# A change to a kernel

A Trainium2 kernel in Tile. Each change is traced through the code before it is run; then its result is given, and at the end why.

## The inputs

From the reference program:

~~~python
D_MODEL = 1024
BATCH = 1
SEQ = 2048
DEPTH = 1
D_MIX = D_MODEL
MLA_HEADS = 8
MLA_NOPE = 64
MLA_ROPE = 32
MLA_V = 64
MLA_Q_RANK = 256
MLA_KV_RANK = 128
MLA_WIDTH = MLA_HEADS * MLA_V
HG_HEADS = 4
HG_EXPAND = 128
HG_WIDTH = D_MIX - MLA_WIDTH
HG_HEAD_V = HG_WIDTH // HG_HEADS
HG_FDIM = HG_HEADS * HG_EXPAND
HG_CHUNK = 64
Q_BLOCK = 128
ROPE_THETA = 10000.0
EPS = 1e-6
IN_SPLITS = (MLA_Q_RANK, MLA_KV_RANK, MLA_ROPE, MLA_WIDTH,
             HG_FDIM, HG_FDIM, HG_WIDTH, HG_WIDTH)
D_IN = MLA_Q_RANK + MLA_KV_RANK + MLA_ROPE + MLA_WIDTH + 2 * HG_FDIM + 2 * HG_WIDTH
kernel_name = "hybrid_mla_hgrn2_parallel_heads"
_drawn_inputs = setup_inputs
def setup_inputs(seed: int = 0) -> dict:
    key = jax.random.key(seed)
    ks = jax.random.split(key, 12)
    nrm = jax.random.normal
    x = nrm(ks[0], (BATCH, SEQ, D_MODEL), jnp.float32)
    start = jax.random.randint(ks[1], (BATCH, 1), 0, 1024, dtype=jnp.int32)
    positions = (start + jnp.arange(SEQ, dtype=jnp.int32)[None, :]).astype(jnp.int32)
    ln_g = 1.0 + 0.02 * nrm(ks[2], (DEPTH, D_MODEL), jnp.float32)
    w_in = nrm(ks[3], (DEPTH, D_MODEL, D_IN), jnp.float32) * D_MODEL ** -0.5
    q_a_norm_g = 1.0 + 0.02 * nrm(ks[4], (DEPTH, MLA_Q_RANK), jnp.float32)
    w_q_b = nrm(ks[5], (DEPTH, MLA_Q_RANK, MLA_HEADS * (MLA_NOPE + MLA_ROPE)), jnp.float32) * MLA_Q_RANK ** -0.5
    kv_a_norm_g = 1.0 + 0.02 * nrm(ks[6], (DEPTH, MLA_KV_RANK), jnp.float32)
    w_kv_b = nrm(ks[7], (DEPTH, MLA_KV_RANK, MLA_HEADS * (MLA_NOPE + MLA_V)), jnp.float32) * MLA_KV_RANK ** -0.5
    hg_lower_bounds = nrm(ks[8], (DEPTH + 1, HG_FDIM), jnp.float32)
    hg_norm_g = 1.0 + 0.02 * nrm(ks[9], (DEPTH, HG_WIDTH), jnp.float32)
    w_out = nrm(ks[10], (DEPTH, D_MIX, D_MODEL), jnp.float32) * D_MIX ** -0.5
    final_norm_g = 1.0 + 0.02 * nrm(ks[11], (D_MODEL,), jnp.float32)
    return {"x": x, "positions": positions, "ln_g": ln_g, "w_in": w_in,
            "q_a_norm_g": q_a_norm_g, "w_q_b": w_q_b, "kv_a_norm_g": kv_a_norm_g,
            "w_kv_b": w_kv_b, "hg_lower_bounds": hg_lower_bounds, "hg_norm_g": hg_norm_g,
            "w_out": w_out, "final_norm_g": final_norm_g}
def setup_inputs(seed=0):
    import zlib
    import numpy as np
    out = dict(_drawn_inputs(seed))
    spreads = {}
    factors = {'ln_g': 4.877,
     'q_a_norm_g': 8.0,
     'kv_a_norm_g': 8.0,
     'hg_norm_g': 7.487,
     'final_norm_g': 2.827}
    for name, (base, spread) in spreads.items():
        noise = np.random.default_rng([zlib.crc32(name.encode()), seed]).standard_normal(out[name].shape)
        drawn = base * np.exp(spread * noise) if base else spread * noise
        out[name] = __import__('jax').numpy.asarray(drawn.astype(out[name].dtype))
    for name, factor in factors.items():
        out[name] = (out[name] * factor).astype(out[name].dtype)
    return out
~~~

## The kernel

This version passes the check below.

~~~python
import math
from contextlib import ExitStack
import numpy as np
import concourse.bass as bass
import concourse.tile as tile
from concourse import mybir
from concourse._compat import with_exitstack
F32 = mybir.dt.float32
F32R = mybir.dt.float32r
I32 = mybir.dt.int32
U8 = mybir.dt.uint8
BF16 = mybir.dt.bfloat16
AF = mybir.ActivationFunctionType
ALU = mybir.AluOpType
AX = mybir.AxisListType
S = 2048
D = 1024
KT = D // 128
NBLK = S // 128
NCHK = S // 512
QR, KVR, RP, NOPE, VD = 256, 128, 32, 64, 64
HEADS = 8
O_KV, O_ROPE, O_GATE, O_HQ, O_HF, O_V, O_GH = 256, 384, 416, 928, 1440, 1952, 2464
EPS = 1e-6
LEVELS = (4, 8, 16, 32, 64)
ORDER = (0, 1, 2, 3, 4, 5, 6, 7)
FIRST0 = [(0, ("v", 1)), (0, ("q", 1)), (0, ("k", 2))]
FIRST1 = [(0, ("v", 2))]
FIRST2 = [(0, ("k", 3)), (0, ("v", 3))]
LO = 1
GT = 3
KB = 1
MAGIC = 12582912.0
TWO_PI = 2.0 * math.pi
C1 = 6.28125
C2 = math.floor((TWO_PI - C1) * 2.0 ** 18) / 2.0 ** 18
C3 = TWO_PI - C1 - C2
PI_LO = 3.1415925
def level_masks():
    s = np.arange(128)[:, None]
    t = np.arange(128)[None, :]
    m = np.zeros((128, 128 + 4 * 64), np.float32)
    m[:, 0:128] = (s // 4 == t // 4) & (s <= t)
    for i, b in enumerate(LEVELS[:-1]):
        m[:, 128 + 64 * i:192 + 64 * i] = (s // (2 * b) == t[:, :64] // b) & ((s // b) % 2 == 0)
    return m
@with_exitstack
def hybrid_kernel(ctx: ExitStack, tc: tile.TileContext, x, positions, ln_g, w_in, q_a_norm_g, w_q_b,
                  kv_a_norm_g, w_kv_b, hg_lower_bounds, hg_norm_g, w_out, final_norm_g,
                  c_ident, c_masks, c_inv, out):
    nc = tc.nc
    V, A, G, PE, DMA = nc.vector, nc.scalar, nc.gpsimd, nc.tensor, nc.sync
    def f32(ap):
        return ap.bitcast(F32)
    def mm3(ps, l_hi, l_lo, r_hi, r_lo, start, stop):
        PE.matmul(ps, l_hi, r_hi, start=start, stop=False)
        PE.matmul(ps, l_hi, r_lo, start=False, stop=False)
        PE.matmul(ps, l_lo, r_hi, start=False, stop=stop)
    def rms_scale(pool, ssq, n, dim, tag):
        r = pool.tile([128, n], F32, tag=tag, name=tag)
        G.tensor_scalar(out=r, in0=ssq, scalar1=1.0 / dim, scalar2=EPS, op0=ALU.mult, op1=ALU.add)
        r2 = pool.tile([128, n], F32, tag=tag + "p", name=tag + "p")
        G.tensor_tensor(r2, r, neghalf[:, :n], ALU.pow)
        return r2
    ps = ctx.enter_context(tc.tile_pool(name="ps", bufs=1, space=bass.MemoryType.PSUM))
    dram = ctx.enter_context(tc.tile_pool(name="dram", bufs=1, space=bass.MemoryType.DRAM))
    const = ctx.enter_context(tc.tile_pool(name="const", bufs=1))
    small = ctx.enter_context(tc.tile_pool(name="small", bufs=4))
    def bank(tag, bufs, shape=(128, 512)):
        return ps.tile(list(shape), F32, tag=tag, bufs=bufs, name="ps_" + tag)
    def mmb(shape=(128, 512)):
        return bank("mm", 3, shape)
    def tpb(shape=(128, 512)):
        return bank("tp", 3, shape)
    latq_d = dram.tile([QR, S], F32, name="latq_d")
    latkv_d = dram.tile([KVR, S], F32, name="latkv_d")
    gate_d = dram.tile([S, HEADS * VD], F32, name="gate_d")
    y_d = [dram.tile([D, 512], F32, name=f"y_d{i}") for i in range(NCHK)]
    kpe_d = dram.tile([2 * RP, S], F32, name="kpe_d")
    cs_d = dram.tile([2 * RP, S], F32, name="cs_d")
    ones = const.tile([128, 1], F32, name="ones")
    G.memset(ones, 1.0)
    ident = const.tile([128, 128], F32, name="ident")
    DMA.dma_start(ident, c_ident)
    masks = const.tile([128, 384], U8, name="masks")
    neghalf = const.tile([128, 8], F32, name="neghalf")
    G.memset(neghalf, -0.5)
    lng = const.tile([128, KT], F32, name="lng")
    DMA.dma_start(lng, ln_g.rearrange("(k p) -> p k", p=128))
    cosT = const.tile([128, NBLK, 16], F32, name="cosT")
    sinT = const.tile([128, NBLK, 16], F32, name="sinT")
    kr = const.tile([128, NBLK, 32], F32, name="kr")
    p1 = ExitStack()
    p1r = ExitStack()
    hp_ = p1.enter_context(tc.tile_pool(name="hp", bufs=2, side="left"))
    wp = p1.enter_context(tc.tile_pool(name="wp", bufs=10, side="left"))
    st = p1.enter_context(tc.tile_pool(name="st", bufs=2, side="left"))
    raw = p1r.enter_context(tc.tile_pool(name="raw", bufs=1, side="right"))
    hg = p1r.enter_context(tc.tile_pool(name="hg", bufs=1, side="right"))
    mk32 = st.tile([128, 384], F32, tag="lo", bufs=LO, name="lo")
    DMA.dma_start(mk32, c_masks)
    V.tensor_copy(masks, mk32)
    lbr = hg.tile([128, 2, 4], F32, name="lbr")
    DMA.dma_start(lbr, hg_lower_bounds.rearrange("l (h p) -> p l h", p=128))
    lbm = hg.tile([128, 4], F32, name="lbm")
    V.tensor_tensor(lbm, lbr[:, 0], lbr[:, 1], ALU.max)
    lbe = hg.tile([128, 2, 4], F32, name="lbe")
    for l in range(2):
        V.tensor_tensor(lbe[:, l], lbr[:, l], lbm, ALU.subtract)
    A.activation(lbe, lbe, AF.Exp)
    lbs = hg.tile([128, 4], F32, name="lbs")
    V.tensor_tensor(lbs, lbe[:, 0], lbe[:, 1], ALU.add)
    V.reciprocal(lbs, lbs)
    lb = hg.tile([128, 4], F32, name="lb")
    V.tensor_tensor(lb, lbe[:, 0], lbs, ALU.mult)
    oml = hg.tile([128, 4], F32, name="oml")
    V.tensor_scalar(out=oml, in0=lb, scalar1=-1.0, scalar2=1.0, op0=ALU.mult, op1=ALU.add)
    at_buf = [hg.tile([128, 512], F32, name=f"at{i}") for i in range(2)]
    kd_buf = [hg.tile([128, 512], F32, name=f"kd{i}") for i in range(4)]
    for t in at_buf + kd_buf:
        G.memset(t, 0.0)
    cnt = {"at": 0, "kd": 0}
    def rot(name, bufs):
        t = bufs[cnt[name] % len(bufs)]
        cnt[name] += 1
        return t
    state = [None] * 4
    def merge(*lists):
        keyed = []
        for li, l in enumerate(lists):
            keyed += [((i + 0.5) / len(l), li, f) for i, f in enumerate(l)]
        for _, _, f in sorted(keyed, key=lambda t: t[:2]):
            f()
    def load_h(c):
        h = {}
        def block(b):
            if b == 0:
                h["hi"] = hp_.tile([128, KT, 512], F32R, tag="hh", name="hh")
                h["lo"] = hp_.tile([128, KT, 512], F32R, tag="hl", name="hl")
            r0 = c * 512 + b * 128
            spare = {2: "rv", 3: "rv", 4: "rg", 5: "rg"}.get(r0 // 128)
            if spare:
                if b % 2 == 0:
                    h["x2"] = raw.tile([128, 2, D], F32, tag=spare, name=spare)
                xt = h["x2"][:, b % 2]
            else:
                xt = st.tile([128, D], F32, tag="xt", name="xt")
            DMA.dma_start(xt, x[r0:r0 + 128, :])
            ssq = small.tile([128, 1], F32, tag="ssq", name="ssq")
            junk = st.tile([128, D], BF16, tag="junk", bufs=1, name="junk")
            A.activation(junk, xt, AF.Square, accum_out=ssq)
            rs = rms_scale(small, ssq, 1, D, "rx")
            V.tensor_scalar(out=xt, in0=xt, scalar1=rs, scalar2=None, op0=ALU.mult)
            for q in range(2):
                tp = tpb((128, 4, 128))
                for i in range(4):
                    k = q * 4 + i
                    PE.transpose(tp[:, i], xt[:, k * 128:(k + 1) * 128], ident)
                dst = (slice(None), slice(q * 4, q * 4 + 4), slice(b * 128, (b + 1) * 128))
                A.copy(h["hi"][dst], tp)
                V.tensor_tensor(h["lo"][dst], tp, f32(h["hi"][dst]), ALU.subtract)
        return h, [lambda b=b: block(b) for b in range(4)]
    def load_w(cols, tiles):
        width = sum(w for _, w in cols)
        def pair(k2):
            wr = hg.tile([128, 2, width], F32, tag="wr", bufs=3, name="wr")
            o = 0
            for c0, w in cols:
                DMA.dma_start(wr[:, :, o:o + w],
                              w_in[k2 * 256:(k2 + 1) * 256, c0:c0 + w].rearrange("(k p) n -> p k n", p=128))
                o += w
            for j in range(2):
                k = 2 * k2 + j
                wt = wp.tile([128, 2, width], F32R, tag="w", name="w")
                A.activation(wt[:, 0], wr[:, j], AF.Copy, scale=lng[:, k:k + 1])
                V.scalar_tensor_tensor(out=wt[:, 1], in0=wr[:, j], scalar=lng[:, k:k + 1], in1=f32(wt[:, 0]),
                                       op0=ALU.mult, op1=ALU.subtract)
                tiles.append(wt)
        for k2 in range(KT // 2):
            pair(k2)
    def feat_major(w, m, h):
        p = mmb()
        for k in range(KT):
            sl = slice(m * 128, (m + 1) * 128)
            mm3(p, w[k][:, 0, sl], w[k][:, 1, sl], h["hi"][:, k], h["lo"][:, k], k == 0, k == KT - 1)
        return p
    def tok_major(p, w, h, b):
        sl = slice(b * 128, (b + 1) * 128)
        for k in range(KT):
            mm3(p, h["hi"][:, k, sl], h["lo"][:, k, sl], w[k][:, 0], w[k][:, 1], k == 0, k == KT - 1)
    def lat_q(half, h):
        w, cur = [], {}
        def block(c, b):
            gb = half * 8 + c * 4 + b
            if b % 2 == 0:
                cur["lts"] = []
            p = mmb((128, 288))
            tok_major(p, w, h[c], b)
            lt = hg.tile([128, QR], F32, tag="lt", bufs=3, name="lt")
            ssq = small.tile([128, 1], F32, tag="ssq", name="ssq")
            V.tensor_copy(lt, p[:, 0:QR])
            A.copy(kr[:, gb], p[:, QR:288])
            junk = st.tile([128, QR], BF16, tag="junk", bufs=1, name="junk")
            A.activation(junk, lt, AF.Square, accum_out=ssq)
            rs = rms_scale(small, ssq, 1, QR, "rq")
            V.tensor_scalar(out=lt, in0=lt, scalar1=rs, scalar2=None, op0=ALU.mult)
            cur["lts"].append(lt)
        def flush(c, b):
            tp = tpb((128, 2, 256))
            for j in range(2):
                for k in range(2):
                    PE.transpose(tp[:, k, j * 128:(j + 1) * 128], cur["old"][j][:, k * 128:(k + 1) * 128], ident)
            lo = st.tile([128, 2, 256], F32, tag="lo", bufs=LO, name="lo")
            A.copy(lo, tp)
            t0 = half * 1024 + c * 512 + (b // 2) * 256
            DMA.dma_start(latq_d[:, t0:t0 + 256].rearrange("(k p) t -> p k t", p=128), lo)
        def step(n):
            if n < 8:
                block(n // 4, n % 4)
            if n % 2 == 0 and n >= 2:
                flush((n - 2) // 4, (n - 2) % 4)
            if n < 8 and n % 2 == 1:
                cur["old"] = cur["lts"]
        def rope():
            b0 = half * 8
            t1 = st.tile([128, 8, 16], F32, tag="gt", bufs=GT, name="gt")
            t2 = st.tile([128, 8, 16], F32, tag="gt", bufs=GT, name="gt")
            t3 = st.tile([128, 8, 16], F32, tag="gt", bufs=GT, name="gt")
            k1, k2 = kr[:, b0:b0 + 8, 0:16], kr[:, b0:b0 + 8, 16:32]
            cs, sn = cosT[:, b0:b0 + 8], sinT[:, b0:b0 + 8]
            G.tensor_tensor(t1, k2, sn, ALU.mult)
            G.tensor_tensor(t2, k1, sn, ALU.mult)
            G.tensor_tensor(t3, k1, cs, ALU.mult)
            G.tensor_tensor(k1, t3, t1, ALU.subtract)
            G.tensor_tensor(t3, k2, cs, ALU.mult)
            G.tensor_tensor(k2, t3, t2, ALU.add)
        def kpe():
            for c in range(2):
                tp = tpb()
                for i in range(4):
                    PE.transpose(tp[0:32, i * 128:(i + 1) * 128], kr[:, half * 8 + c * 4 + i], ident)
                lo = st.tile([32, 512], F32, tag="lo", bufs=LO, name="lo")
                A.copy(lo, tp[0:32])
                t0 = half * 1024 + c * 512
                DMA.dma_start(kpe_d[:, t0:t0 + 512].rearrange("(r p) t -> p r t", r=2),
                              lo.unsqueeze(1).broadcast_to([32, 2, 512]))
        return ([lambda: load_w([(0, QR), (O_ROPE, RP)], w)] + [lambda n=n: step(n) for n in range(9)] + [rope, kpe])
    def gate_out(src, gb, g0, width):
        DMA.dma_start(gate_d[gb * 128:(gb + 1) * 128, g0:g0 + width], src[:, :width])
    def lat_kv(half, h):
        w, cur = [], {}
        def block(c, b):
            gb = half * 8 + c * 4 + b
            p = mmb((128, 312))
            tok_major(p, w, h[c], b)
            gt = st.tile([128, 328], F32, tag="gt", bufs=GT, name="gt")
            A.copy(gt[:, 0:312], p)
            gate_out(gt[:, 128:312], gb, 0, 184)
            ssq = small.tile([128, 1], F32, tag="ssq", name="ssq")
            junk = st.tile([128, KVR], BF16, tag="junk", bufs=1, name="junk")
            A.activation(junk, gt[:, 0:128], AF.Square, accum_out=ssq)
            rs = rms_scale(small, ssq, 1, KVR, "rq")
            if b == 0:
                cur["lt"] = st.tile([128, 4, KVR], F32, tag="lk", bufs=1, name="lk")
            V.tensor_scalar(out=cur["lt"][:, b], in0=gt[:, 0:128], scalar1=rs, scalar2=None, op0=ALU.mult)
            if b == 3:
                cur["old"] = cur["lt"]
        def flush(c):
            tp = tpb()
            for b in range(4):
                PE.transpose(tp[:, b * 128:(b + 1) * 128], cur["old"][:, b], ident)
            lo = st.tile([128, 512], F32, tag="lo", bufs=LO, name="lo")
            A.copy(lo, tp)
            t0 = half * 1024 + c * 512
            DMA.dma_start(latkv_d[:, t0:t0 + 512], lo)
        items = [lambda: load_w([(O_KV, KVR), (O_GATE, 184)], w)]
        for n in range(8):
            items.append(lambda n=n: block(n // 4, n % 4))
            if n == 4:
                items.append(lambda: flush(0))
        items.append(lambda: flush(1))
        return items
    def gates(half, h):
        w = []
        def block(c, b):
            gb = half * 8 + c * 4 + b
            p = mmb((128, 328))
            tok_major(p, w, h[c], b)
            gt = st.tile([128, 328], F32, tag="gt", bufs=GT, name="gt")
            V.tensor_copy(gt, p)
            gate_out(gt, gb, 184, 328)
        return [lambda: load_w([(O_GATE + 184, 328)], w)] + [lambda n=n: block(n // 4, n % 4) for n in range(8)]
    def hg_proj(hp2, h):
        r = {}
        items = []
        def alloc():
            r["f"] = raw.tile([128, 2, 1024], F32, tag="rf", name="rf")
            r["q"] = raw.tile([128, 2, 1024], F32, tag="rq", name="rq")
            r["v"] = raw.tile([128, 8, 256], F32, tag="rv", name="rv")
            r["g"] = raw.tile([128, 8, 256], F32, tag="rg", name="rg")
        def feat(w, key, c, m):
            p = feat_major(w, m, h[c])
            A.copy(r[key][:, m, c * 512:(c + 1) * 512], p)
        def tok(w, key, c, b2):
            p = mmb((128, 2, 256))
            for j in range(2):
                tok_major(p[:, j], w, h[c], b2 * 2 + j)
            V.tensor_copy(r[key][:, c * 4 + b2 * 2:c * 4 + b2 * 2 + 2], p)
        def act_fq():
            A.activation(r["f"], r["f"], AF.Sigmoid)
            A.activation(r["q"], r["q"], AF.Silu)
        def act_g():
            A.activation(r["g"], r["g"], AF.Silu)
        def group(off, key, fn):
            w = []
            its = [lambda: load_w([(off + hp2 * 256, 256)], w)]
            for c in range(2):
                for m in range(2):
                    its.append(lambda c=c, m=m: fn(w, key, c, m))
            return its
        fq = [alloc] + group(O_HF, "f", feat) + group(O_HQ, "q", feat) + [act_fq]
        gv = group(O_V, "v", tok) + group(O_GH, "g", tok) + [act_g]
        return r, fq, gv
    def hg_pre(hp2, raws, c):
        sl = slice(c * 512, (c + 1) * 512)
        us = [{}, {}]
        def pre():
            for m in range(2):
                f = us[m]["f"] = raws["f"][:, m, sl]
                us[m]["q"] = raws["q"][:, m, sl]
                hd = hp2 * 2 + m
                V.tensor_scalar(out=f, in0=f, scalar1=oml[:, hd:hd + 1], scalar2=lb[:, hd:hd + 1],
                                op0=ALU.mult, op1=ALU.add)
            g2 = hg.tile([128, 2, 512], F32, tag="g", bufs=1, name="g")
            A.activation(g2, raws["f"][:, :, sl], AF.Ln)
            k2 = hg.tile([128, 2, 512], F32, tag="k", bufs=KB, name="k")
            V.tensor_scalar(out=k2, in0=raws["f"][:, :, sl], scalar1=-1.0, scalar2=1.0, op0=ALU.mult, op1=ALU.add)
            for m in range(2):
                u = us[m]
                u["g"], u["k"] = g2[:, m], k2[:, m]
                u["G"] = hg.tile([128, 512], F32, tag="G", bufs=2, name="G")
                for i in range(4):
                    cs = slice(i * 128, (i + 1) * 128)
                    V.tensor_tensor_scan(u["G"][:, cs], ones.broadcast_to([128, 128]), u["g"][:, cs], 0.0, ALU.mult, ALU.add)
                u["at"] = rot("at", at_buf)
        return us, pre
    def hg_unit(chunk, hd, m, raws, c, u):
        lvt = "ab"[m]
        def level1():
            k, q, Gc, at = u["k"], u["q"], u["G"], u["at"]
            dd = hg.tile([128, 512], F32, tag="dd", bufs=3, name="dd")
            G4 = Gc.rearrange("p (n c) -> p n c", c=4)
            G.tensor_tensor(dd.rearrange("p (n c) -> p n c", c=4), G4, G4[:, :, 1:2].broadcast_to([128, 128, 4]),
                            ALU.subtract)
            kd = rot("kd", kd_buf)
            A.activation(kd, dd, AF.Exp, scale=-1.0)
            A.activation(dd, dd, AF.Exp)
            V.tensor_tensor(kd, kd, k, ALU.mult)
            V.tensor_tensor(dd, dd, q, ALU.mult)
            lv = bank(lvt, 1, (128, 4, 128))
            for i in range(4):
                sl = slice(i * 128, (i + 1) * 128)
                PE.matmul(lv[:, i], kd[:, sl], dd[:, sl], start=True, stop=True)
            V.copy_predicated(at.rearrange("p (a t) -> p a t", a=4),
                              masks[:, 0:128].unsqueeze(1).broadcast_to([128, 4, 128]), lv)
        def level(li):
            b = LEVELS[li]
            k, q, Gc, at = u["k"], u["q"], u["G"], u["at"]
            n = 512 // (2 * b)
            Gv = Gc.rearrange("p (n t b) -> p n t b", t=2, b=b)
            dd = hg.tile([128, n, 2, b], F32, tag="dd", bufs=3, name="dd")
            ref = Gv[:, :, 0, b - 1:b].broadcast_to([128, n, 2 * b])
            G.tensor_tensor(dd.rearrange("p n t b -> p n (t b)"), Gc.rearrange("p (n c) -> p n c", c=2 * b), ref,
                            ALU.subtract)
            A.activation(dd[:, :, 0], dd[:, :, 0], AF.Exp, scale=-1.0)
            A.activation(dd[:, :, 1], dd[:, :, 1], AF.Exp)
            kv_ = k.rearrange("p (n t b) -> p n t b", t=2, b=b)
            qv_ = q.rearrange("p (n t b) -> p n t b", t=2, b=b)
            qd = hg.tile([128, 256], F32, tag="qd", bufs=4, name="qd")
            kd = rot("kd", kd_buf)
            V.tensor_tensor(kd.rearrange("p (n t b) -> p n t b", t=2, b=b)[:, :, 0], kv_[:, :, 0], dd[:, :, 0], ALU.mult)
            V.tensor_tensor(qd.rearrange("p (n b) -> p n b", b=b), qv_[:, :, 1], dd[:, :, 1], ALU.mult)
            if li % 2 == 0:
                u["lv"] = bank(lvt, 1, (128, 2, 4, 64))
            lv = u["lv"][:, li % 2]
            ms = 128 - b
            for i in range(4):
                PE.matmul(lv[:ms, i], kd[:, i * 128:i * 128 + ms], qd[:, i * 64:(i + 1) * 64], start=True, stop=True)
            if b == 64:
                A.copy(at[:64].rearrange("p (a t) -> p a t", a=4)[:, :, 64:128], lv[:64])
            else:
                mk = masks[:ms, 128 + 64 * li:192 + 64 * li]
                V.copy_predicated(
                    at[:ms].rearrange("p (m t b) -> p m t b", t=2, b=b)[:, :, 1],
                    mk.unsqueeze(1).broadcast_to([ms, 4, 64]).rearrange("p a (n b) -> p a n b", b=b),
                    lv[:ms].rearrange("p a (n b) -> p a n b", b=b))
        def inter():
            k, q, Gc = u["k"], u["q"], u["G"]
            eG = u["eG"] = hg.tile([128, 512], F32, tag="eG", bufs=1, name="eG")
            A.activation(eG, Gc, AF.Exp)
            u["qt"] = hg.tile([128, 512], F32, tag="qt", bufs=1, name="qt")
            V.tensor_tensor(u["qt"], q, eG, ALU.mult)
            de = hg.tile([128, 4, 128], F32, tag="dd", bufs=3, name="dd")
            G4 = Gc.rearrange("p (a t) -> p a t", a=4)
            G.tensor_tensor(de, G4, G4[:, :, 127:128].broadcast_to([128, 4, 128]), ALU.subtract)
            A.activation(de, de, AF.Exp, scale=-1.0)
            de = de.rearrange("p a t -> p (a t)")
            V.tensor_tensor(de, de, k, ALU.mult)
            tp = tpb()
            for i in range(4):
                PE.transpose(tp[:, i * 128:(i + 1) * 128], de[:, i * 128:(i + 1) * 128], ident)
            u["kt"] = hg.tile([128, 512], F32, tag="kt", bufs=1, name="kt")
            A.copy(u["kt"], tp)
        def outputs():
            at, qt, kt, eG = u["at"], u["qt"], u["kt"], u["eG"]
            ds = tpb((128, 4, 128))
            vs = [raws["v"][:, c * 4 + i, m * 128:(m + 1) * 128] for i in range(4)]
            last = chunk == NCHK - 1
            for i in range(4):
                if not (last and i == 3):
                    PE.matmul(ds[:, i], kt[:, i * 128:(i + 1) * 128], vs[i], start=True, stop=True)
            o = u["o"] = tpb((128, 4, 128))
            for i in range(4):
                cur = state[hd]
                PE.matmul(o[:, i], at[:, i * 128:(i + 1) * 128], vs[i], start=True, stop=False)
                PE.matmul(o[:, i], qt[:, i * 128:(i + 1) * 128], cur, start=False, stop=True)
                if not (last and i == 3):
                    nxt = hg.tile([128, 128], F32, tag=f"S{hd}", bufs=2, name=f"S{hd}")
                    V.scalar_tensor_tensor(out=nxt, in0=cur, scalar=eG[:, i * 128 + 127:i * 128 + 128], in1=ds[:, i],
                                           op0=ALU.mult, op1=ALU.add)
                    state[hd] = nxt
        def norm():
            o = u["o"]
            sq = u["sq"] = hg.tile([128, 4, 128], F32, tag="sq", bufs=1, name="sq")
            A.activation(sq, o, AF.Square)
            ssq = small.tile([128, 4], F32, tag="ssq4", name="ssq4")
            V.tensor_reduce(ssq, sq, AX.X, ALU.add)
            rs = rms_scale(small, ssq, 4, 128, "ro")
            for i in range(4):
                V.scalar_tensor_tensor(out=sq[:, i], in0=o[:, i], scalar=rs[:, i:i + 1],
                                       in1=raws["g"][:, c * 4 + i, m * 128:(m + 1) * 128], op0=ALU.mult, op1=ALU.mult)
        def flush():
            sq = u["sq"]
            tp = tpb()
            for i in range(4):
                PE.transpose(tp[:, i * 128:(i + 1) * 128], sq[:, i], ident)
            yt = hg.tile([128, 512], F32, tag="yt", bufs=1, name="yt")
            A.copy(yt, tp)
            DMA.dma_start(y_d[chunk][512 + hd * 128:512 + (hd + 1) * 128, :], yt)
        return [level1] + [lambda li=li: level(li) for li in range(len(LEVELS))] + [inter, outputs, norm], flush
    def hg_units(half, hp2, raws):
        items, pend = [], []
        for c in range(2):
            us, pre = hg_pre(hp2, raws, c)
            its, fls = zip(*[hg_unit(half * 2 + c, hp2 * 2 + m, m, raws, c, us[m]) for m in range(2)])
            both = [pre] + [f for pair in zip(*its) for f in pair]
            items += both[:4] + pend + both[4:]
            pend = list(fls)
        return items + pend
    def trig():
        pi = st.tile([128, NBLK], I32, tag="pi", bufs=1, name="pi")
        DMA.dma_start(pi, positions.rearrange("(b p) -> p b", p=128))
        pf = st.tile([128, NBLK], F32, tag="pf", bufs=1, name="pf")
        V.tensor_copy(pf, pi)
        iv = st.tile([128, 16], F32, tag="iv", bufs=1, name="iv")
        DMA.dma_start(iv, c_inv)
        ang = st.tile([128, NBLK, 16], F32, tag="gt", bufs=GT, name="gt")
        V.tensor_tensor(ang, pf.unsqueeze(2).broadcast_to([128, NBLK, 16]),
                        iv.unsqueeze(1).broadcast_to([128, NBLK, 16]), ALU.mult)
        for dst, quarter in ((sinT, 0.0), (cosT, 0.25)):
            n = hg.tile([128, NBLK, 16], F32, tag="lt", bufs=3, name="trn")
            r = st.tile([128, NBLK, 16], F32, tag="lo", bufs=LO, name="trr")
            V.tensor_scalar(out=n, in0=ang, scalar1=1.0 / TWO_PI, scalar2=quarter, op0=ALU.mult, op1=ALU.add)
            V.tensor_scalar(out=n, in0=n, scalar1=MAGIC, scalar2=None, op0=ALU.add)
            V.tensor_scalar(out=n, in0=n, scalar1=-MAGIC, scalar2=None, op0=ALU.add)
            src = ang
            for cc in (C1, C2, C3):
                V.scalar_tensor_tensor(out=r, in0=n, scalar=-cc, in1=src, op0=ALU.mult, op1=ALU.add)
                src = r
            if quarter:
                V.tensor_scalar(out=r, in0=r, scalar1=math.pi / 2, scalar2=None, op0=ALU.add)
            V.tensor_scalar(out=r, in0=r, scalar1=PI_LO, scalar2=-PI_LO, op0=ALU.min, op1=ALU.max)
            A.activation(dst, r, AF.Sin)
        for w, src in ((0, cosT), (1, sinT)):
            for c in range(NCHK):
                tp = tpb()
                for i in range(4):
                    PE.transpose(tp[0:16, i * 128:(i + 1) * 128], src[:, c * 4 + i], ident)
                lo = st.tile([16, 512], F32, tag="lo", bufs=LO, name="lo")
                V.tensor_copy(lo, tp[0:16])
                DMA.dma_start(cs_d[w * 32:w * 32 + 32, c * 512:(c + 1) * 512].rearrange("(r p) t -> p r t", r=2),
                              lo.unsqueeze(1).broadcast_to([16, 2, 512]))
    for hd in range(4):
        s0 = hg.tile([128, 128], F32, tag=f"S{hd}", bufs=2, name=f"S{hd}")
        G.memset(s0, 0.0)
        state[hd] = s0
    def run(items):
        for f in items:
            f()
    hA, itA = zip(*[load_h(c) for c in range(2)])
    NV = 14
    run(itA[0])
    hng = const.tile([128, 4], F32, name="hng")
    DMA.dma_start(hng, hg_norm_g.rearrange("(k p) -> p k", p=128))
    gq = const.tile([128, 2], F32, name="gq")
    gkv = const.tile([128, 1], F32, name="gkv")
    mneg = const.tile([128, 128], BF16, name="mneg")
    idb = const.tile([128, 128], BF16, name="idb")
    DMA.dma_start(gq, q_a_norm_g.rearrange("(k p) -> p k", p=128))
    DMA.dma_start(gkv, kv_a_norm_g.rearrange("(p o) -> p o", o=1))
    V.tensor_scalar(out=gq, in0=gq, scalar1=1.0 / math.sqrt(NOPE + RP), scalar2=None, op0=ALU.mult)
    G.tensor_copy(idb, ident)
    G.memset(mneg, 0.0)
    G.affine_select(out=mneg, in_=mneg, compare_op=ALU.is_ge, fill=-(2.0 ** 100), base=0,
                    pattern=[[-1, 128]], channel_multiplier=1)
    raws, fq, gv = hg_proj(0, hA)
    merge(fq[:4], itA[1])
    run(fq[4:])
    U = hg_units(0, 0, raws)
    merge(U[:NV], gv + [trig])
    merge(U[NV:], lat_q(0, hA))
    raws, fq, gv = hg_proj(1, hA)
    run(fq)
    hB, itB = zip(*[load_h(c + 2) for c in range(2)])
    U = hg_units(0, 1, raws)
    merge(U[:NV], gv)
    ga = gates(0, hA)
    raws2, fq2, gv2 = hg_proj(0, hB)
    merge(U[NV:], lat_kv(0, hA) + ga[:5] + [f for p in zip(ga[5:], itB[0]) for f in p])
    merge(fq2[:4], itB[1])
    raws, fq, gv = raws2, fq2, gv2
    run(fq[4:])
    U = hg_units(1, 0, raws)
    merge(U[:NV], gv)
    merge(U[NV:], lat_q(1, hB))
    raws, fq, gv = hg_proj(1, hB)
    run(fq)
    U = hg_units(1, 1, raws)
    merge(U[:NV], gv)
    merge(U[NV:], lat_kv(1, hB))
    run(gates(1, hB))
    p1r.close()
    p2 = ExitStack()
    p2r = ExitStack()
    lat = p2r.enter_context(tc.tile_pool(name="lat", bufs=1, side="right"))
    c_f = lat.tile([128, S], F32, name="c_f")
    c_hi = lat.tile([128, S], F32R, name="c_hi")
    c_lo = lat.tile([128, S], F32R, name="c_lo")
    wv = lat.tile([128, HEADS, VD], F32, name="wv")
    wk_hi = lat.tile([128, HEADS, NOPE], F32R, name="wk_hi")
    wk_lo = lat.tile([128, HEADS, NOPE], F32R, name="wk_lo")
    q_hi = lat.tile([128, 2, S], F32R, name="q_hi")
    q_lo = lat.tile([128, 2, S], F32R, name="q_lo")
    csT = lat.tile([128, S], F32, name="csT")
    k_hi0 = lat.tile([128, S], F32R, name="k_hi0")
    k_lo0 = lat.tile([128, S], F32R, name="k_lo0")
    def load_wq(h):
        wf = lat.tile([128, 2, 128], F32, tag="wf", bufs=1, name="wf")
        DMA.dma_start(wf[:, :, 0:96], w_q_b[:, h * 96:(h + 1) * 96].rearrange("(k p) n -> p k n", p=128))
        for k in range(2):
            V.tensor_scalar(out=wf[:, k, 0:96], in0=wf[:, k, 0:96], scalar1=gq[:, k:k + 1], scalar2=None,
                            op0=ALU.mult)
        G.tensor_scalar(out=wf[:, :, 96:112], in0=wf[:, :, 80:96], scalar1=-1.0, scalar2=None, op0=ALU.mult)
        G.tensor_copy(wf[:, :, 112:128], wf[:, :, 64:80])
        wqh = lat.tile([128, 2, 128], F32R, tag="wqh", bufs=1, name="wqh")
        wql = lat.tile([128, 2, 128], F32R, tag="wql", bufs=1, name="wql")
        A.copy(wqh, wf)
        G.tensor_tensor(wql, wf, f32(wqh), ALU.subtract)
        return wqh, wql
    G.memset(csT[0:64, 0:1024], 1.0)
    wkv = csT[:, 1024:2048].rearrange("p (h n) -> p h n", h=HEADS)
    DMA.dma_start(wkv, w_kv_b.rearrange("p (h n) -> p h n", h=HEADS))
    V.tensor_scalar(out=wkv, in0=wkv, scalar1=gkv, scalar2=None, op0=ALU.mult)
    A.copy(wk_hi, wkv[:, :, 0:NOPE])
    V.tensor_tensor(wk_lo, wkv[:, :, 0:NOPE], f32(wk_hi), ALU.subtract)
    V.tensor_copy(wv, wkv[:, :, NOPE:128])
    def load_c(sl):
        DMA.dma_start(c_f[:, sl], latkv_d[:, sl])
    def split_c(sl):
        A.copy(c_hi[:, sl], c_f[:, sl])
        V.tensor_tensor(c_lo[:, sl], c_f[:, sl], f32(c_hi[:, sl]), ALU.subtract)
    def load_q(sl):
        DMA.dma_start(f32(q_lo[:, :, sl]), latq_d[:, sl].rearrange("(k p) t -> p k t", p=128))
    def split_q(sl):
        A.copy(q_hi[:, :, sl], f32(q_lo[:, :, sl]))
        V.tensor_tensor(q_lo[:, :, sl], f32(q_lo[:, :, sl]), f32(q_hi[:, :, sl]), ALU.subtract)
    def load_cs(sl):
        DMA.dma_start(csT[64:128, sl], cs_d[:, sl])
    def load_rope(kl, sl):
        DMA.dma_start(f32(kl[64:128, sl]), kpe_d[:, sl])
    def split_rope(kh, kl, sl):
        A.copy(kh[64:128, sl], f32(kl[64:128, sl]))
        V.tensor_tensor(kl[64:128, sl], f32(kl[64:128, sl]), f32(kh[64:128, sl]), ALU.subtract)
    T0, T1, T2, T3 = slice(0, 512), slice(512, 1024), slice(1024, 2048), slice(512, 2048)
    load_c(T0)
    wq0 = load_wq(0)
    load_q(T0)
    load_cs(slice(0, 1024))
    load_rope(k_lo0, T0)
    split_c(T0)
    split_q(T0)
    split_rope(k_hi0, k_lo0, T0)
    load_c(T1)
    load_q(T1)
    load_rope(k_lo0, T3)
    G.memset(csT[0:64, 1024:2048], 1.0)
    load_cs(T2)
    load_c(T2)
    load_q(T2)
    p1.close()
    wk = p2.enter_context(tc.tile_pool(name="wk", bufs=2, side="left"))
    big = p2.enter_context(tc.tile_pool(name="big", bufs=1, side="left"))
    wk2 = p2.enter_context(tc.tile_pool(name="wk2", bufs=2, side="left"))
    k_hi1 = big.tile([128, S], F32R, name="k_hi1")
    k_lo1 = big.tile([128, S], F32R, name="k_lo1")
    k_hi, k_lo = (k_hi0, k_hi1), (k_lo0, k_lo1)
    heads = [None] * HEADS
    stash = {}
    def prep(h):
        hd = {"k": (k_hi[h % 2], k_lo[h % 2]), "q": [None] * NCHK}
        heads[h] = hd
        def start():
            if h % 2 == 0:
                stash["k"] = wk.tile([64, S], F32, tag="ks", bufs=1, name="ks")
                stash["v"] = wk.tile([128, NBLK, VD], F32, tag="vs", bufs=1, name="vs")
            hd["gate"] = wk2.tile([128, NBLK, VD], F32, tag="gate", name="gate")
            DMA.dma_start(hd["gate"], gate_d[:, h * VD:(h + 1) * VD].rearrange("(b p) n -> p b n", p=128))
            hd["wq"] = wq0 if h == 0 else load_wq(h)
            hd["v"] = wk.tile([128, NBLK, 2, VD], F32R, tag="vp", name="vp")
            if h == 1:
                load_rope(k_lo1, slice(0, S))
                split_rope(k_hi1, k_lo1, slice(0, S))
        def silu():
            A.activation(hd["gate"], hd["gate"], AF.Silu)
        def value(b4):
            vp, vs = hd["v"], stash["v"]
            bs = slice(b4 * 4, b4 * 4 + 4)
            if h % 2 == 0:
                p = mmb((128, 4, 2, VD))
                for i in range(4):
                    b = b4 * 4 + i
                    PE.matmul(p[:, i], c_f[:, b * 128:(b + 1) * 128], wv[:, h:h + 2], start=True, stop=True)
                A.copy(vp[:, bs, 0], p[:, :, 0])
                V.tensor_tensor(vp[:, bs, 1], p[:, :, 0], f32(vp[:, bs, 0]), ALU.subtract)
                A.copy(vs[:, bs], p[:, :, 1])
            else:
                A.copy(vp[:, bs, 0], vs[:, bs])
                G.tensor_tensor(vp[:, bs, 1], vs[:, bs], f32(vp[:, bs, 0]), ALU.subtract)
        def key(c):
            kh, kl = hd["k"]
            ks = stash["k"]
            sl = slice(c * 512, (c + 1) * 512)
            if h % 2 == 0:
                p = mmb()
                mm3(p, wk_hi[:, h:h + 2].rearrange("p a b -> p (a b)"), wk_lo[:, h:h + 2].rearrange("p a b -> p (a b)"),
                    c_hi[:, sl], c_lo[:, sl], True, True)
                A.copy(kh[0:64, sl], p[0:64])
                V.tensor_tensor(kl[0:64, sl], p[0:64], f32(kh[0:64, sl]), ALU.subtract)
                A.copy(ks[:, sl], p[64:128])
            else:
                A.copy(kh[0:64, sl], ks[:, sl])
                G.tensor_tensor(kl[0:64, sl], ks[:, sl], f32(kh[0:64, sl]), ALU.subtract)
        def query(c):
            wqh, wql = hd["wq"]
            sl = slice(c * 512, (c + 1) * 512)
            p = mmb()
            for k in range(2):
                mm3(p, wqh[:, k], wql[:, k], q_hi[:, k, sl], q_lo[:, k, sl], k == 0, k == 1)
            qf = wk.tile([128, 512], F32, tag="qf", bufs=1, name="qf")
            V.tensor_tensor(qf, p, csT[:, sl], ALU.mult)
            qh = wk.tile([128, 512], F32R, tag="qh", bufs=2, name="qh")
            ql = wk.tile([128, 512], F32R, tag="ql", bufs=2, name="ql")
            A.copy(qh, qf)
            G.tensor_tensor(ql, qf, f32(qh), ALU.subtract)
            hd["q"][c] = (qh, ql)
        its = {"start": start, "silu": silu}
        for c in range(NCHK):
            its["k", c] = lambda c=c: key(c)
            its["v", c] = lambda c=c: value(c)
            its["q", c] = lambda c=c: query(c)
        return its
    def key_chunks(nk):
        w = [512] * (nk // 512) + ([nk % 512] if nk % 512 else [])
        if len(w) > 1 and w[-1] == 128:
            w[-2:] = [384, 256]
        o = [sum(w[:i]) for i in range(len(w))]
        return list(zip(o, w))
    def stage_a(h, j, ctx_):
        hd = heads[h]
        items = []
        ctx_["ri"] = [None, None]
        ctx_["rows"] = [None, None]
        def score(i, kc):
            kh, kl = hd["k"]
            qh, ql = hd["q"][j // 2]
            qb = 2 * j + i
            qs = slice(((j % 2) * 2 + i) * 128, ((j % 2) * 2 + i + 1) * 128)
            nk = (qb + 1) * 128
            chunks = key_chunks(nk)
            if kc == 0:
                ctx_["rows"][i] = wk2.tile([128, S], F32, tag="sn", bufs=4, name="sn")
                ctx_["mx"] = small.tile([128, 4], F32, tag="mx", name="mx")
            sn, mx = ctx_["rows"][i], ctx_["mx"]
            k0, w = chunks[kc]
            ks = slice(k0, k0 + w)
            p = mmb()
            lastc = kc == len(chunks) - 1
            PE.matmul(p[:, :w], qh[:, qs], kh[:, ks], start=True, stop=False)
            PE.matmul(p[:, :w], qh[:, qs], kl[:, ks], start=False, stop=False)
            PE.matmul(p[:, :w], ql[:, qs], kh[:, ks], start=False, stop=not lastc)
            if lastc:
                PE.matmul(p[:, w - 128:w], idb, mneg, start=False, stop=True)
            V.tensor_scalar(out=sn[:, ks], in0=p[:, :w], scalar1=-1.0, scalar2=mx[:, kc - 1:kc] if kc else None,
                            op0=ALU.mult, op1=ALU.min, accum_out=mx[:, kc:kc + 1])
            if lastc:
                rs = small.tile([128, 1], F32, tag="rs", name="rs")
                A.activation(sn[:, :nk], sn[:, :nk], AF.Exp, bias=mx[:, kc:kc + 1], scale=-1.0, accum_out=rs)
                ri = small.tile([128, 1], F32, tag="ri", bufs=6, name="ri")
                V.reciprocal(ri, rs)
                ctx_["ri"][i] = ri
        for i in range(2):
            for kc in range(len(key_chunks((2 * j + i + 1) * 128))):
                items.append(lambda i=i, kc=kc: score(i, kc))
        return items
    def stage_b(h, j, ctx_, par):
        hd = heads[h]
        ng = j + 1
        pt = [None] * ng
        acc = {}
        def gate():
            gp = ctx_["gp"] = wk.tile([128, 128], F32, tag="gp", bufs=2, name="gp")
            for i in range(2):
                G.tensor_scalar(out=gp[:, i * 64:(i + 1) * 64],
                                in0=hd["gate"][:, 2 * j + i],
                                scalar1=ctx_["ri"][i], scalar2=None, op0=ALU.mult)
        def trans(g):
            kb = 2 * g
            end = g == ng - 1
            w = 384 if end else 512
            tp = tpb()
            prow = ctx_["rows"]
            for u in range(2):
                for i in range(2):
                    if end and u == 1 and i == 0:
                        continue
                    o = u * 256 + i * 128 - (128 if end and u == 1 else 0)
                    PE.transpose(tp[:, o:o + 128], prow[i][:, (kb + u) * 128:(kb + u + 1) * 128], ident)
            ph = wk2.tile([128, 512], F32R, tag="ph", bufs=3, name="ph")
            pl = wk2.tile([128, 512], F32R, tag="pl", bufs=3, name="pl")
            A.copy(ph[:, :w], tp[:, :w])
            V.tensor_tensor(pl[:, :w], tp[:, :w], f32(ph[:, :w]), ALU.subtract)
            pt[g] = (ph, pl)
        def apply(g):
            if g == 0:
                acc["av"] = bank("a" if par else "b", 1, (128, 256))
            av, vp = acc["av"], hd["v"]
            ph, pl = pt[g]
            end = g == ng - 1
            for u in range(2):
                st_, en = g == 0 and u == 0, end and u == 1
                vv = vp[:, 2 * g + u].rearrange("p a b -> p (a b)")
                rng = slice(256, 384) if en else slice(u * 256, u * 256 + 256)
                dst = av[:, 128:256] if en else av
                PE.matmul(dst, vv, ph[:, rng], start=st_, stop=False)
                PE.matmul(dst, vv, pl[:, rng], start=False, stop=en)
        def finish():
            av = acc["av"]
            gT = mmb()
            PE.transpose(gT[:, 0:128], ctx_["gp"], ident)
            gs = wk.tile([64, 256], F32, tag="og", bufs=1, name="og")
            for i in range(2):
                A.copy(gs[:, i * 128:(i + 1) * 128], gT[i * 64:(i + 1) * 64, 0:128])
            tmp = wk.tile([64, 256], F32, tag="oa", name="oa")
            A.copy(tmp, av[64:128])
            V.tensor_tensor(tmp, av[0:64], tmp, ALU.add)
            G.tensor_tensor(tmp, tmp, gs, ALU.mult)
            c0 = (j % 2) * 256
            DMA.dma_start(y_d[j // 2][h * 64:(h + 1) * 64, c0:c0 + 256], tmp)
        items = [lambda: (gate(), trans(0))]
        for g in range(ng):
            if g + 1 < ng:
                items.append(lambda g=g: trans(g + 1))
            items.append(lambda g=g: apply(g))
        items.append(finish)
        return items
    w_hi, w_lo = [], []
    def load_wout():
        p2r.close()
        wo = p2r.enter_context(tc.tile_pool(name="wo", bufs=1, side="right"))
        for k2 in range(KT // 2):
            wr = wk.tile([128, 2, D], F32, tag="vp", name="vp")
            DMA.dma_start(wr, w_out[k2 * 256:(k2 + 1) * 256, :].rearrange("(k p) n -> p k n", p=128))
            for j in range(2):
                k = 2 * k2 + j
                a = wo.tile([128, D], F32R, name=f"wo_hi{k}")
                b = wo.tile([128, D], F32R, name=f"wo_lo{k}")
                if k < 4:
                    A.copy(a, wr[:, j])
                    G.tensor_tensor(b, wr[:, j], f32(a), ALU.subtract)
                else:
                    A.activation(a, wr[:, j], AF.Copy, scale=hng[:, k - 4:k - 3])
                    V.scalar_tensor_tensor(out=b, in0=wr[:, j], scalar=hng[:, k - 4:k - 3], in1=f32(a), op0=ALU.mult,
                                           op1=ALU.subtract)
                w_hi.append(a)
                w_lo.append(b)
    NP = len(ORDER)
    seq = [(h, j) for h in range(HEADS) for j in ORDER]
    plan = {n: [] for n in range(len(seq))}
    for h in range(1, HEADS):
        base = (h - 1) * NP
        plan[base + 1] += [(h, "start"), (h, "silu")]
        for c in range(NCHK):
            plan[base + 2 + c] += [(h, ("k", c)), (h, ("v", c))]
    for n in range(2, len(seq)):
        h, j = seq[n]
        if j % 2 == 0 and n > 2:
            plan[n - 2].append((h, ("q", j // 2)))
    plan[0] += FIRST0
    plan[1] += FIRST1
    plan[2] += FIRST2
    parts = {0: prep(0)}
    def part(h, key_):
        def do():
            if h not in parts:
                parts[h] = prep(h)
            parts[h][key_]()
        return do
    for key_ in ("start", ("k", 0), ("q", 0), ("v", 0)):
        parts[0][key_]()
    cur = {}
    split_c(T1)
    parts[0]["k", 1]()
    run(stage_a(*seq[0], cur))
    split_q(T1)
    split_rope(k_hi0, k_lo0, T3)
    split_c(T2)
    parts[0]["silu"]()
    split_q(T2)
    for n, (h, j) in enumerate(seq):
        side = [part(*a) for a in plan[n]]
        nxt = {}
        a_items = stage_a(*seq[n + 1], nxt) if n + 1 < len(seq) else []
        if n == (HEADS - 1) * NP + NP - 3:
            run(side)
            side = []
            load_wout()
        merge(a_items, stage_b(h, j, cur, n % 2), side)
        cur = nxt
    p3 = ExitStack()
    op = p3.enter_context(tc.tile_pool(name="op", bufs=2, side="right"))
    fng = wk.tile([128, D], F32, tag="ks", bufs=1, name="ks")
    DMA.dma_start(fng, final_norm_g.rearrange("(o n) -> o n", o=1).broadcast_to([128, D]))
    for b in range(NBLK):
        c, r0 = b // 4, b * 128
        t0 = (b % 4) * 128
        yh = op.tile([128, KT, 128], F32R, tag="yh", name="yh")
        yl = op.tile([128, KT, 128], F32R, tag="yl", name="yl")
        DMA.dma_start(f32(yl), y_d[c][:, t0:t0 + 128].rearrange("(k p) t -> p k t", p=128))
        A.copy(yh, f32(yl))
        V.tensor_tensor(yl, f32(yl), f32(yh), ALU.subtract)
        xt = wk.tile([128, D], F32, tag="vp", name="vp")
        DMA.dma_start(xt, x[r0:r0 + 128, :])
        for n in range(2):
            p = mmb()
            ns = slice(n * 512, (n + 1) * 512)
            for k in range(KT):
                mm3(p, yh[:, k], yl[:, k], w_hi[k][:, ns], w_lo[k][:, ns], k == 0, k == KT - 1)
            V.tensor_tensor(xt[:, ns], p, xt[:, ns], ALU.add)
        ssq = small.tile([128, 1], F32, tag="ssq", name="ssq")
        ot = wk2.tile([128, D], F32, tag="sn", bufs=4, name="sn")
        A.activation(ot, xt, AF.Square, accum_out=ssq)
        rs = rms_scale(small, ssq, 1, D, "rx")
        V.scalar_tensor_tensor(out=ot, in0=xt, scalar=rs, in1=fng, op0=ALU.mult, op1=ALU.mult)
        DMA.dma_start(out[r0:r0 + 128, :], ot)
    p3.close()
    p2r.close()
    p2.close()
def kernel(x, positions, ln_g, w_in, q_a_norm_g, w_q_b, kv_a_norm_g, w_kv_b, hg_lower_bounds, hg_norm_g,
           w_out, final_norm_g):
    import concourse.bacc as bacc
    from concourse.bass_utils import run_bass_kernel_spmd
    inv = np.power(np.float32(10000.0), -np.arange(16, dtype=np.float32) / np.float32(16)).astype(np.float32)
    vals = {
        "x": np.asarray(x)[0], "positions": np.asarray(positions)[0], "ln_g": np.asarray(ln_g)[0],
        "w_in": np.asarray(w_in)[0], "q_a_norm_g": np.asarray(q_a_norm_g)[0], "w_q_b": np.asarray(w_q_b)[0],
        "kv_a_norm_g": np.asarray(kv_a_norm_g)[0], "w_kv_b": np.asarray(w_kv_b)[0],
        "hg_lower_bounds": np.asarray(hg_lower_bounds), "hg_norm_g": np.asarray(hg_norm_g)[0],
        "w_out": np.asarray(w_out)[0], "final_norm_g": np.asarray(final_norm_g),
        "c_ident": np.eye(128, dtype=np.float32), "c_masks": level_masks(),
        "c_inv": np.ascontiguousarray(np.broadcast_to(inv, (128, 16))),
    }
    nc = bacc.Bacc("TRN2", target_bir_lowering=False, num_devices=1)
    arrays, args = {}, []
    for name, a in vals.items():
        a = np.ascontiguousarray(a)
        arrays["in_" + name] = a
        args.append(nc.dram_tensor("in_" + name, a.shape, mybir.dt.from_np(a.dtype), kind="ExternalInput").ap())
    args.append(nc.dram_tensor("out_0", (S, D), F32, kind="ExternalOutput").ap())
    with tile.TileContext(nc, schedule_with_timeline_sim=True) as tc:
        hybrid_kernel(tc, *args)
    r = run_bass_kernel_spmd(nc, [arrays], core_ids=[0])
    return r.results[0]["out_0"].reshape(1, S, D)
~~~

## The check

Each version is built for the chip and then run in the instruction-level simulator with its race detector on. The run must end, and the outputs must be finite and agree with the reference within bounds. A version can fail by a data race, a semaphore race, a deadlock, NaN or inf, wrong values, a read of memory that it has not written, or a refusal by the build. The simulator fills memory that was never written with NaN and refuses most reads of bytes that still belong to an earlier tile. Tile gives a tile its slot at its first write; tiles of one tag take their slots in the order in which the code first writes them, while other ready work may be reordered; a deadlock over slots is found when the kernel is built.

## Change 1, to the kernel above

~~~diff
--- before.py
+++ after.py
@@ -23,7 +23,9 @@
 O_KV, O_ROPE, O_GATE, O_HQ, O_HF, O_V, O_GH = 256, 384, 416, 928, 1440, 1952, 2464
 EPS = 1e-6
 LEVELS = (4, 8, 16, 32, 64)
-ORDER = (0, 1, 2, 3, 4, 5, 6, 7)
+LEAD = (-2.5, -2.5, 0, 0, 0, 0, 0, 0)
+PREP = 2
+WV = ()
 FIRST0 = [(0, ("v", 1)), (0, ("q", 1)), (0, ("k", 2))]
 FIRST1 = [(0, ("v", 2))]
 FIRST2 = [(0, ("k", 3)), (0, ("v", 3))]
@@ -445,7 +447,7 @@
             for i in range(4):
                 PE.transpose(tp[:, i * 128:(i + 1) * 128], sq[:, i], ident)
             yt = hg.tile([128, 512], F32, tag="yt", bufs=1, name="yt")
-            A.copy(yt, tp)
+            A.activation(yt, tp, AF.Copy, scale=hng[:, hd:hd + 1])
             DMA.dma_start(y_d[chunk][512 + hd * 128:512 + (hd + 1) * 128, :], yt)
         return [level1] + [lambda li=li: level(li) for li in range(len(LEVELS))] + [inter, outputs, norm], flush
     def hg_units(half, hp2, raws):
@@ -794,27 +796,22 @@
                 k = 2 * k2 + j
                 a = wo.tile([128, D], F32R, name=f"wo_hi{k}")
                 b = wo.tile([128, D], F32R, name=f"wo_lo{k}")
-                if k < 4:
-                    A.copy(a, wr[:, j])
-                    G.tensor_tensor(b, wr[:, j], f32(a), ALU.subtract)
-                else:
-                    A.activation(a, wr[:, j], AF.Copy, scale=hng[:, k - 4:k - 3])
-                    V.scalar_tensor_tensor(out=b, in0=wr[:, j], scalar=hng[:, k - 4:k - 3], in1=f32(a), op0=ALU.mult,
-                                           op1=ALU.subtract)
+                A.copy(a, wr[:, j])
+                (V if k in WV else G).tensor_tensor(b, wr[:, j], f32(a), ALU.subtract)
                 w_hi.append(a)
                 w_lo.append(b)
-    NP = len(ORDER)
-    seq = [(h, j) for h in range(HEADS) for j in ORDER]
+    seq = sorted([(h, j) for h in range(HEADS) for j in range(8)], key=lambda t: t[0] * 8 + t[1] + LEAD[t[1]] * (t[0] > 0))
+    at_ = {p: n for n, p in enumerate(seq)}
     plan = {n: [] for n in range(len(seq))}
-    for h in range(1, HEADS):
-        base = (h - 1) * NP
-        plan[base + 1] += [(h, "start"), (h, "silu")]
-        for c in range(NCHK):
-            plan[base + 2 + c] += [(h, ("k", c)), (h, ("v", c))]
-    for n in range(2, len(seq)):
-        h, j = seq[n]
-        if j % 2 == 0 and n > 2:
-            plan[n - 2].append((h, ("q", j // 2)))
+    for h in range(HEADS):
+        if h:
+            plan[at_[h - 1, PREP]] += [(h, "start"), (h, "silu")]
+            for c in range(NCHK):
+                plan[at_[h - 1, PREP + c]] += [(h, ("k", c)), (h, ("v", c))]
+            plan[at_[h - 1, PREP + 1]].append((h, ("q", 0)))
+            plan[at_[h, 1]].append((h, ("q", 1)))
+        plan[at_[h, 2]].append((h, ("q", 2)))
+        plan[at_[h, 5 if h < HEADS - 1 else 4]].append((h, ("q", 3)))
     plan[0] += FIRST0
     plan[1] += FIRST1
     plan[2] += FIRST2
@@ -840,7 +837,7 @@
         side = [part(*a) for a in plan[n]]
         nxt = {}
         a_items = stage_a(*seq[n + 1], nxt) if n + 1 < len(seq) else []
-        if n == (HEADS - 1) * NP + NP - 3:
+        if n == at_[HEADS - 1, 5]:
             run(side)
             side = []
             load_wout()
~~~

### Trace

1. The hunks, in order.
 - Constants: `ORDER` goes; `LEAD`, `PREP = 2` and `WV = ()` come in.
 - `hg_unit.flush`: the copy of PSUM `tp` into `yt` gains a per-partition scale `hng[:, hd:hd + 1]`.
 - `load_wout`: the scaled branch for k >= 4 goes; `(V if k in WV else G)` does the subtraction for every k.
 - `seq`, `at_`, `plan`: a new order of (head, block) pairs and new places for start, silu, k, v and q. This touches tags `wf`, `wqh`, `wql`, `vp`, `gate`, `ks`, `vs`, `qf`, `qh`, `ql`, `sn`, PSUM `mm`, `a`, `b`, and the key tiles.
 - The `load_wout` trigger becomes `n == at_[HEADS - 1, 5]`.

2. The `flush` scale. Who writes `hng` before it is read? `DMA.dma_start(hng, hg_norm_g.rearrange("(k p) -> p k", p=128))` follows `run(itA[0])`, and the first flush comes from `merge(U[:NV], gv + [trig])`, which is later. The closure looks `hng` up at call time. The source is PSUM fp32, the output is SBUF fp32 and the scale is a [128,1] SBUF operand, which the Trainium skill's ScalarE page allows. After the transpose the partition is the feature within head hd, and y row 512+hd*128+p pairs with column hd of `hng`. Previously w_out row k*128+p was scaled by column k-4, which is hd. The product is mathematically the same. This closes.

3. `load_wout`. `k in ()` is false, so G subtracts two SBUF tensors into SBUF `b`. No PSUM operand reaches G. `wr[:, j]` and `a` are both written before. This closes.

4. `seq` by hand. Keys for h > 0 are 8h-2.5 and 8h-1.5 for j = 0 and 1, and 8h+j otherwise. The start is n=0..5: (0,0)..(0,5); n=6 (1,0); n=7 (0,6); n=8 (1,1); n=9 (0,7); n=10..13 (1,2)..(1,5); n=14 (2,0); n=15 (1,6); n=16 (2,1); n=17 (1,7). The end is n=54 (7,0), 55 (6,6), 56 (7,1), 57 (6,7), 58..63 (7,2)..(7,7). There are 64 entries without ties. `at_[7,5]` is 61, which equals the old 56+8-3.

5. `plan` by hand.
 - n=2: q(0,2), then start(1), silu(1), k(1,0), v(1,0), then FIRST2.
 - n=3: k(1,1), v(1,1), q(1,0).
 - n=4: k(1,2), v(1,2).
 - n=5: q(0,3), k(1,3), v(1,3).
 - n=8: q(1,1). n=10: q(1,2), start(2), k(2,0), v(2,0). n=11: k(2,1), v(2,1), q(2,0). n=13: q(1,3) and the last k and v of head 2.

6. Key tiles, `vp` and `gate`. Does head 2 overwrite head 0 too early? Score (0,7) is written in iteration 8 and `stage_b(0,7)` in iteration 9. Head 2 starts in iteration 10, so two slots of `vp` and `gate` suffice in code order. `stash` of head 0 is last read by k(1,3) and v(1,3) at n=5, before the new `ks` and `vs` at n=10. This closes.

7. `qh` and `ql`, `bufs=2`. The order of tiles is q(0,0), q(0,1), q(0,2), q(1,0), q(0,3), q(1,1), q(1,2), q(2,0), q(1,3). Fourth, q(1,0) at n=3 replaces q(0,1), whose last score (0,3) is written at n=2. Fifth, q(0,3) at n=5 replaces q(0,2), last read by score (0,5) at n=4. Sixth, q(1,1) at n=8 replaces q(1,0), last read by score (1,1) at n=7. Seventh, q(1,2) at n=10 replaces q(0,3), last read by (0,7) at n=8. As far as the reads of these tiles go, the rotation holds.

8. The weights that the queries read. `wqh = lat.tile([128, 2, 128], F32R, tag="wqh", bufs=1, name="wqh")` has one slot, as has `wql`. Head 0's pair comes from `wq0 = load_wq(0)`. Head 1's is written at n=2 through `hd["wq"] = wq0 if h == 0 else load_wq(h)`. Head 0's pair is still read by q(0,3) at n=5. So `A.copy(wqh, wf)` for head 1 cannot take the slot until the matmuls of q(0,3) are done.

9. Is that by itself fatal? In the old plan start(1) was at n=1, with q(0,2) at n=2 and q(0,3) at n=4. The waiting copy could be passed by other ready work, and q(0,3) needed nothing made from head 1's weights, because q(1,0) was only at n=6. So a late reader of the old tile is harmless while nothing, such as a tag, puts a consumer of the new tile ahead of that reader.

10. Does a tag do so now? q(1,0) is at n=3 and q(0,3) at n=5. Both run `p = mmb()`, tag `mm`, and both write `qf` (`bufs=1`), `qh` and `ql`.
 - q(1,0)'s first write of its `mm` tile is the matmul with `wqh[:, k]` of head 1, so it waits for head 1's `wqh`.
 - Head 1's `wqh` waits for the release of head 0's, hence for the matmuls of q(0,3).
 - Those matmuls first write q(0,3)'s `mm` tile, which comes after q(1,0)'s in the code. Tiles of one tag are first written in code order, so q(0,3) waits for q(1,0).
 The ring is closed. Three slots of `mm` do not help, since the order of first writes holds them, not only the count.

11. Could another order inside an iteration undo it? `merge` interleaves only lists of one iteration; q(1,0) and q(0,3) are two iterations apart. q(0,3) is in `plan[at_[0,5]]`, as only head 7 takes `at_[h,4]`. The same ring recurs for each later pair: q(2,0) at n=11 against q(1,3) at n=13.

12. The remaining places. At n=61 `p2r.close()` follows q(7,3) at n=60, the last query, so no `lat` reader is left. `bank("a" if par else "b", ...)` still alternates with n. `sn` has four slots at two per item, as before. k(1,0) at n=2 precedes score (1,0) at n=5. Nothing further turns up.

13. Weighing. The scale move and the new block order hold. The single-slot `wqh` and `wql` do not: q(1,0) sits ahead of q(0,3) while needing weights whose slot q(0,3) still keeps. The ring comes from code order and holds on every schedule, and it is found while slots are assigned, before any value is computed. The forecast is a slot deadlock reported by the build.

Verdict before the run: it deadlocks (chance of passing: 4 in 100).

### Result

The version deadlocked.

~~~text
DeadlockException: Deadlock detected!
Tile wf_9121 (needed by I-9122, InstDMACopy from kernel.py::561) is waiting for a slot of tag 'wf' (without tag= or offset=, a tile's tag is its name) of pool 'lat' (bufs=1); all of that tag's slots are held by wf_8135.
Tile wqh_8141 (needed by I-8143, InstTensorCopy from kernel.py::569) is waiting for a slot of tag 'wqh' (without tag= or offset=, a tile's tag is its name) of pool 'lat' (bufs=1); all of that tag's slots are held by wqh_7824.
Tile gate_9119 (needed by I-9120, InstDMACopy from kernel.py::629) is waiting for a slot of tag 'gate' (without tag= or offset=, a tile's tag is its name) of pool 'wk2' (bufs=2); all of that tag's slots are held by gate_7860, gate_8133.
Tile ps_tp_8416 (needed by I-8417, InstMatmult from kernel.py::749) is waiting for a slot of tag 'tp' of pool 'ps' (bufs=3); all of that tag's slots are held by ps_tp_8356, ps_tp_8372, ps_tp_8393.
If the tiles on a line above must be live at the same time, raise bufs= for their tag or give some of them another tag.
  line 896, in kernel: with tile.TileContext(nc, schedule_with_timeline_sim=True) as tc:
~~~

## Trying a fix

Step 10 of the trace found this ring. In the message, wqh_8141 is head 1's pair, held back by wqh_7824 of head 0; wf_9121 waits behind the uncopied wf_8135, while gate_9119 and ps_tp_8416 queue further on. Both tags, `wqh` and `wql`, need a second slot.

~~~diff
--- before.py
+++ after.py
@@ -558,5 +558,6 @@
     k_lo0 = lat.tile([128, S], F32R, name="k_lo0")
     def load_wq(h):
-        wf = lat.tile([128, 2, 128], F32, tag="wf", bufs=1, name="wf")
+        wql = lat.tile([128, 2, 128], F32R, tag="wql", bufs=2, name="wql")
+        wf = f32(wql[:, :, :])
         DMA.dma_start(wf[:, :, 0:96], w_q_b[:, h * 96:(h + 1) * 96].rearrange("(k p) n -> p k n", p=128))
         for k in range(2):
@@ -565,6 +566,5 @@
         G.tensor_scalar(out=wf[:, :, 96:112], in0=wf[:, :, 80:96], scalar1=-1.0, scalar2=None, op0=ALU.mult)
         G.tensor_copy(wf[:, :, 112:128], wf[:, :, 64:80])
-        wqh = lat.tile([128, 2, 128], F32R, tag="wqh", bufs=1, name="wqh")
-        wql = lat.tile([128, 2, 128], F32R, tag="wql", bufs=1, name="wql")
+        wqh = lat.tile([128, 2, 128], F32R, tag="wqh", bufs=2, name="wqh")
         A.copy(wqh, wf)
         G.tensor_tensor(wql, wf, f32(wqh), ALU.subtract)
~~~

Head 1's weights no longer wait for q(0,3), and head 2's, at n=10, follow its reads. Two extra slots would add 2 KiB and bring a count of about 206 KiB to the 208 KiB limit; staging in `wql`, as `q_lo` does, drops `wf` and leaves 207. The in-place subtraction matches elements exactly. Slots of `qh`, `ql`, `vp` and `gate` recount cleanly. The space total and an unseen second ring remain the risks. Chance of passing: 86 in 100.

The patched version was refused by the build.

~~~text
DOES NOT COMPILE: [INTERNAL_ERROR] [NCC_INLA001] Unhandled exception with message: === BIR verification failed ===
Reason: Instruction output is consumed by FP32r matmult I-7872 but is not rounded to FP32r
Instruction: I-7819
Opcode: DMACopy
Instruction Source: (DMACopy: I-7819)Source Kernel "kernel:"File "kernel.py",line 562
Output index: 0
Argument AP:
Access Pattern: [[256,128],[128,2],[1,96]]
Offset: 0
Memory Location: {wql_7818}@SB<0,225248>(128x1024)#Internal DebugInfo: <wql_7818||[128, 2, 128]>
[cut]
~~~

### A second try, on top of the first

The first try cured the deadlock: the build now gets past slot assignment, and its refusal comes from the staging that the try added. I-7819 is the `DMACopy` into `wql_7818`, columns 0 to 95 of each of two rows, through `wf = f32(wql[:, :, :])`. Those are unrounded fp32 bytes in a tile that FP32r matmul I-7872 reads; the later subtraction into `wql` does not satisfy the verifier here. The message is cut after that. `wf` must be an F32 tile of its own again, with both pairs kept. That returns the count to 208 KiB. `tmp` in `finish`, tag `oa`, has two slots of 1 KiB; one slot brings it back to 207 KiB, which the build placed.

~~~diff
--- before.py
+++ after.py
@@ -559,5 +559,5 @@
     def load_wq(h):
         wql = lat.tile([128, 2, 128], F32R, tag="wql", bufs=2, name="wql")
-        wf = f32(wql[:, :, :])
+        wf = lat.tile([128, 2, 128], F32, tag="wf", bufs=1, name="wf")
         DMA.dma_start(wf[:, :, 0:96], w_q_b[:, h * 96:(h + 1) * 96].rearrange("(k p) n -> p k n", p=128))
         for k in range(2):
@@ -773,5 +773,5 @@
             for i in range(2):
                 A.copy(gs[:, i * 128:(i + 1) * 128], gT[i * 64:(i + 1) * 64, 0:128])
-            tmp = wk.tile([64, 256], F32, tag="oa", name="oa")
+            tmp = wk.tile([64, 256], F32, tag="oa", bufs=1, name="oa")
             A.copy(tmp, av[64:128])
             V.tensor_tensor(tmp, av[0:64], tmp, ALU.add)
~~~

`A.copy(wqh, wf)` and the subtraction into `wql` are again the only writers of the matmul operands, as in the passing kernel. One `oa` slot makes each `finish` wait only for the previous store to `y_d`, which needs nothing later, so no ring arises. `lat` grows by 1 KiB and `wk` shrinks by 1 KiB; while the first phase's left pools are open, the count stays lower. Numerical values are unchanged, leaving an overlooked ring as the main risk. Chance of passing: 90 in 100.

The patched version passed the check.

The pass confirms that two slots of `wqh` and `wql` cure the deadlock, for the check; nothing was run on a chip. Whether a range mismatch has any part in the refusal stays unproven. `bufs=1` for `oa` makes the copy into `tmp` wait for the previous store to `y_d`; it is there for space and has no part in curing the ring. No run shows that 208 KiB would not fit, so its need is unproven too.

## Why change 1 failed

When all slots of a tag are held, the tile that must give one up may have a late reader only while nothing, such as the order of a shared tag, puts a user of the new tile ahead of that reader. The new plan breaks this for the query weights. In the earlier kernel head 1 also started early, but its query 0 was at n=6, after query (0,3) at n=4, so the slot could be freed first.

The first try met a second rule: the build refuses an output not rounded to FP32r when it takes that output to reach an FP32r matmul. A DMA through an fp32 view of `wql` broke it; `q_lo` is loaded through such a view too, but over the ranges that `split_q` then rewrites. That this difference decides is not shown.

On a chip. The build stops while the instructions are being ordered, so no program exists and nothing reaches a chip.

The trace in hindsight. The forecast was right. Steps 8 to 10 decided it, and they hold, as do the sequence of step 4 and the query order of step 7. One step is false in a detail: step 2 puts the first flush in `merge(U[:NV], gv + [trig])`, but with `NV = 14` the first flush is item 23 of `U` counted from 0 (19 items of c=0, then four of c=1), so it comes in `merge(U[NV:], lat_q(0, hA))`. That is later still, so `hng` is written first in either case and the step's conclusion stands. The earlier kernel also starts head 1 before q(0,3), and its pass bears out step 9. The build's message shows `wqh_8141` waiting for `wqh_7824`; it does not name the order of the `mm` tiles, which follows from the code, and the pass with two slots agrees with it. Step 7 covered the rotation of `qh` and `ql` only and was limited to that. The patched version keeps the new block order and the moved scale, and its pass bears out the conclusions of steps 2, 3 and 7 in the check.

To carry over. When a plan moves a user of a new tile ahead of a reader of an older tile of the same tag, count whether the new tile needs the older one's slot, however many slots the tag has. If it does, check whether a shared tag's code order or a dependency makes that reader wait for the user, as `mm` does here for the queries and their weights.
